# A change to a kernel

A Trainium2 kernel in raw Bass. Each change is traced through the code before it is run; then its result is given, and at the end why.

## The inputs

From the reference program:

~~~python
D_MODEL = 1024
BATCH = 1
SEQ = 128
DEPTH = 1
DEC_BATCH = 1
DEC_SEQ = 128
PAST_LEN = 128
GRID_W = 64
N_HEADS = 8
HEAD_K = D_MODEL // N_HEADS
HEAD_V = D_MODEL // N_HEADS
HGRN_K = N_HEADS * HEAD_K
HGRN_V = N_HEADS * HEAD_V
CHUNK = 16
CONV_DIM = D_MODEL // 2
CONV_WIDTH = 31
N_EXPERTS = 64
N_GROUPS = 8
TOPK_GROUPS = 4
TOP_K = 8
EXPERT_FF = 256
SHARED_FF = 256
ROUTED_SCALE = 2.5
N_MOD = 6
EPS = 1e-6
IN_COLS = 3 * HGRN_K + 2 * HGRN_V + 2 * CONV_DIM + 2 * D_MODEL
kernel_name = 'hybrid_hgrn2_conformer_moe_prefix_diffusion'
_drawn_inputs = setup_inputs
def setup_inputs(seed: int = 0) -> dict:
    key = jax.random.key(seed)
    ks = jax.random.split(key, 32)
    def nrm(k, shape, scale):
        return jax.random.normal(k, shape, jnp.float32) * scale
    d = D_MODEL
    return {
        'x_prompt': nrm(ks[0], (BATCH, SEQ, d), 1.0),
        'x_sample': nrm(ks[1], (DEC_BATCH, DEC_SEQ, d), 1.0),
        'state_hgrn': nrm(ks[2], (DEC_BATCH, DEPTH, 2, N_HEADS, HEAD_K, HEAD_V), 0.3),
        'c': nrm(ks[3], (DEC_BATCH, d), 1.0),
        'c_ctx': nrm(ks[4], (d,), 1.0),
        'w_ada': nrm(ks[5], (DEPTH, d, N_MOD * d), 0.5 * d ** -0.5),
        'b_ada': nrm(ks[6], (DEPTH, N_MOD * d), 0.02),
        'norm1_g': 1.0 + nrm(ks[7], (DEPTH, d), 0.02),
        'w_in': nrm(ks[8], (DEPTH, d, IN_COLS), d ** -0.5),
        'hgrn_lb_logits': nrm(ks[9], (DEPTH, 2, HGRN_K), 0.5),
        'hgrn_norm_g': 1.0 + nrm(ks[10], (DEPTH, HGRN_V), 0.02),
        'w_proj_hgrn': nrm(ks[11], (DEPTH, HGRN_V, d), HGRN_V ** -0.5),
        'conv_dw_w': nrm(ks[12], (DEPTH, CONV_WIDTH, CONV_DIM), CONV_WIDTH ** -0.5),
        'conv_dw_b': nrm(ks[13], (DEPTH, CONV_DIM), 0.02),
        'conv_norm_g': 1.0 + nrm(ks[14], (DEPTH, CONV_DIM), 0.02),
        'conv_norm_b': nrm(ks[15], (DEPTH, CONV_DIM), 0.02),
        'w_proj_conv': nrm(ks[16], (DEPTH, CONV_DIM, d), CONV_DIM ** -0.5),
        'w_out': nrm(ks[17], (DEPTH, d, d), d ** -0.5),
        'norm2_g': 1.0 + nrm(ks[18], (DEPTH, d), 0.02),
        'w_router': nrm(ks[19], (DEPTH, d, N_EXPERTS), d ** -0.5),
        'router_bias': nrm(ks[20], (DEPTH, N_EXPERTS), 0.01),
        'w_expert_gate_up': nrm(ks[21], (DEPTH, N_EXPERTS, d, 2 * EXPERT_FF), d ** -0.5),
        'w_expert_down': nrm(ks[22], (DEPTH, N_EXPERTS, EXPERT_FF, d), EXPERT_FF ** -0.5),
        'w_shared_gate_up': nrm(ks[23], (DEPTH, d, 2 * SHARED_FF), d ** -0.5),
        'w_shared_down': nrm(ks[24], (DEPTH, SHARED_FF, d), SHARED_FF ** -0.5),
        'final_norm_g': 1.0 + nrm(ks[25], (d,), 0.02),
    }
def setup_inputs(seed=0):
    import zlib
    import numpy as np
    out = dict(_drawn_inputs(seed))
    spreads = {}
    factors = {'state_hgrn': 8.0,
     'norm1_g': 2.875,
     'hgrn_norm_g': 6.231,
     'conv_dw_b': 19.177,
     'conv_norm_g': 29.614,
     'conv_norm_b': 37.912,
     'final_norm_g': 7.965,
     'norm2_g': 4.464,
     'router_bias': 3.184}
    for name, (base, spread) in spreads.items():
        noise = np.random.default_rng([zlib.crc32(name.encode()), seed]).standard_normal(out[name].shape)
        drawn = base * np.exp(spread * noise) if base else spread * noise
        out[name] = jnp.asarray(drawn.astype(out[name].dtype))
    for name, factor in factors.items():
        out[name] = (out[name] * factor).astype(out[name].dtype)
    return out
~~~

## The kernel

This version passes the check below. Parts that the changes do not touch are left out, as marked.

~~~python
from contextlib import ExitStack
import concourse.bass as bass
from concourse import mybir
from concourse.alu_op_type import AluOpType as ALU
ACT = mybir.ActivationFunctionType
F32 = mybir.dt.float32
F32R = mybir.dt.float32r
I32 = mybir.dt.int32
U32 = mybir.dt.uint32
AX = mybir.AxisListType.X
AXES = mybir.AxisListType.XY
P = 128
D = 1024
KD = D // P
NS = 2
T = NS * P
# ... lines 17 to 21 left out
EPS = 1e-6
# ... lines 23 to 76 left out
FIXED_LOADS = next(n for n, (expert, part) in enumerate(SINGLE_LOADS) if expert >= FIXED)
# ... lines 78 to 83 left out
assert len(RANK_OF) == RANKED and len(EXPERT_NO) == NE + 1 and FIXED_LOADS == 3 * NSLOT
# ... lines 85 to 91 left out
C_KEYCOL = C_KEY + NE
C_ALL = C_KEYCOL + 1
X_IOTA, X_RANK = 0, P + 1
# ... lines 95 to 101 stand in the diff
SCRATCH = 128
BASE = 16 * KB + SCRATCH + 128
class Own:
    def __init__(self, eng, sem):
        self.eng, self.sem, self.n = eng, sem, 0
# ... lines 107 to 110 left out
    def wait(self, n=None):
# ... lines 112 to 115 left out
def build(nc, A, outs):
    y_prompt, y_sample, new_state = outs
    ctx = ExitStack()
    with ctx:
        def at(name, kb, shape, dt=F32):
            return nc.alloc_sbuf_tensor_at(name, shape, dt, offset=BASE + int(kb * KB))
        def sem(name):
            return ctx.enter_context(nc.semaphore(name))
# ... lines 124 to 156 left out
        vec = at("vec", 194.5, [P, P])
        small = at("small", 195, [P, 256])
        ones = at("ones", 196, [P, P])
# ... lines 160 to 170 left out
        slot_dn = [at(f"slot_dn{i}", SLOT_PLACES[i][2], [P, 2, D]) for i in range(NSLOT)]
        shift_row = at("shift_row", 128, [P, NS, D])
# ... lines 173 to 193 left out
        e_row = at("e_row", 196.5, [P, NR + 4], I32)
        act_s = at("act_s", 180, [P, 2, T])
        sil_s = at("sil_s", 185, [P, 2, T])
# ... lines 197 to 205 stand in the diff
        def pb(name):
# ... lines 207 to 212 stand in the diff
            return small[:, lo:lo + n]
        gain1 = sm(16, 16)
        gain2 = sm(32, 16)
        lb = sm(48, 16)
        oml = sm(64, 16)
        csig = sm(80, 16)
        ssq = sm(96, 2)
        rms = sm(98, 2)
        ssq_c = sm(100, 2)
        rms_c = sm(102, 2)
        ssq_o = sm(104, 16)
        rms_o = sm(120, 16)
        mhalf = sm(136, 16)
        ms2 = sm(152, 2)
        rms2 = sm(154, 2)
# ... lines 228 to 239 stand in the diff
        s_init = sem("init_done")
        own_dve, own_act = sem("own_dve"), sem("own_act")
        lb_done, s_u1_fourth = sem("lower_bounds_done"), sem("u1_fourth_quarter_then_last_right_columns_loaded")
# ... lines 243 to 255 left out
        conv_done, mean_ready, cen_done, csq_done = map(sem, ("conv_done", "mean_ready", "centred", "conv_squared"))
        cvar_ready, cms_done, crms_done, cdiag_done = map(sem, ("cvar_ready", "cms_done", "crms_done", "cdiag_done"))
        cb_ready, cn_done, cs_done, cact_done = map(sem, ("conv_bcast_ready", "conv_normed", "conv_sig", "conv_act"))
        o_ready, o_squared, o_scaled = sem("o_ready"), sem("o_squared"), sem("o_scaled")
        oms_done, orms_done = sem("o_ms_done"), sem("o_rms_done")
        ob_ready, ob_used = sem("o_by_channel_ready"), sem("o_normed")
# ... lines 262 to 268 stand in the diff
        b_ready, b_copied = map(sem, ("router_shift_ready", "router_shift_copied"))
        lg_done, inv_rms2_done, diag_inv_done = sem("logits_done"), sem("inverse_rms_done"), sem("inverse_rms_diag_done")
        h_hi_done = sem("h2_hi_done")
        sg_ready, sg_done, su_ready, act_s_done = map(sem, ("shared_gate_ready", "shared_silu_done", "shared_up_ready", "shared_act_done"))
        lg_ready, lg_sig, lg_mask = sem("logits_ready"), sem("scores_done"), sem("mask_done")
        shared_done = sem("shared_down_done")
        s_x1_kept, s_x1_back = sem("x1_stored"), sem("x1_loaded")
# ... lines 276 to 282 stand in the diff
        items_ready, items_done = sem("items_ready"), sem("items_done")
        turn_weights_set = sem("weights_beside_identity")
        built, ga_ready, ga_evac, gbk_ready, gbk_evac = map(sem, ("built", "gather_a", "gather_a_evac", "gather_b", "gather_b_evac"))
        pt_ready, pt_evac = sem("sel_t_ready"), sem("sel_t_evac")
# ... lines 287 to 293 stand in the diff
        ADA = (2, 3, 0, 1, 4, 5, 6, 7, 8, 9, 10, 11)
        ADA_GROUPS = ((0, 1), (1, 1), (2, 2), (4, 8))
        ada_group_of = [g for g, (_, n) in enumerate(ADA_GROUPS) for _ in range(n)]
        ada_sums_at = [256 + 8 * ADA[first] for first, _ in ADA_GROUPS]
        ada_after = {name: (4 + n,) for n, name in enumerate(("u2", "q0", "zf0", "zb0", "q1", "zf1"))}
# ... lines 299 to 307 left out
        blocks.append(("pc", A["w_proj_conv"][0].rearrange("(k p) c -> p k c", p=P)))
        blocks += [(f"ph{j}", cols(A["w_proj_hgrn"][0], 512 * j)) for j in range(2)]
        blocks += [(f"wo{j}", cols(A["w_out"][0], 512 * j)) for j in range(2)]
# ... lines 311 to 313 left out
        number = {name: n for n, (name, _) in enumerate(blocks)}
# ... lines 315 to 319 left out
        for n, name in enumerate(("v0", "v1", "og0", "og1", "ga0", "ga1", "gb0", "gb1", "pc", "ph0", "ph1", "wo0")):
# ... lines 321 to 323 left out
        def loaded(eng, name):
            eng.wait_ge(s_w[place[name]], 16 * (in_place[place[name]].index(name) + 1))
# ... lines 326 to 379 left out
        def released(eng, name):
            if name in split[:apart]:
                eng.wait_ge(w_lo_done, 4 * split.index(name) + 4)
            elif name[:3] == "ada":
                eng.wait_ge(part_ready, ADA.index(int(name[3:])) + 1)
# ... lines 385 to 402 left out
        def halves(arr, level):
# ... lines 404 to 455 left out
        def _(sp):
            def load_block(name):
# ... lines 458 to 460 left out
                ks = slice(0, 4 if name == "u1" else tile_of(name).shape[1])
                sp.dma_start(tile_of(name)[:, ks, :], dict(blocks)[name][:, ks, :]).then_inc(s_w[place[name]], 16)
# ... lines 463 to 468 left out
            for s, x in enumerate((A["x_prompt"], A["x_sample"])):
                sp.dma_start(x_tok[:, s, :], x[0]).then_inc(s_x, 16)
            for name, _ in blocks[:-2]:
                load_block(name)
                if name in ("ada3", "ada1"):
                    ks, done = (slice(4, 6), s_u1_third) if name == "ada3" else (slice(6, 8), s_u1_fourth)
                    sp.dma_start(tile_of("u1")[:, ks, :], dict(blocks)["u1"][:, ks, :]).then_inc(done, 16)
                if name == "ada4":
                    sp.dma_start(consts[:, C_MASK:C_ALL], A["consts"][:, C_MASK:C_ALL]).then_inc(s_wr, 16)
                    sp.dma_start(dw[:, :, :].rearrange("p w c -> p (w c)"), A["columns"][:, R_ALL:R_ALL + CW * CC]).then_inc(s_wr, 16)
                    sp.dma_start(b_router[:, :], A["router_bias"].broadcast_to([P, NE])).then_inc(s_wr, 16)
# ... lines 480 to 483 left out
            sp.dma_start(s0[:, :, :], A["state_hgrn"][0, 0].rearrange("a h k v -> k (a h) v")).then_inc(s_s0, 16)
            sp.wait_ge(sh2_evac, 1)
            for s in range(NS):
                sp.dma_start(A["shift_rows"][s], mod_cols[s:NS * KD:NS, :]).then_inc(s_shift_kept, 16)
            released(sp, "pc")
            sp.dma_start(w_r[:, :, :], A["w_router"][0].rearrange("(k p) e -> p k e", p=P)).then_inc(s_wr, 16)
            sp.dma_start(consts_x[:, :], A["consts_x"]).then_inc(s_wr, 16)
# ... lines 491 to 504 left out
            for number in range(EARLY_CHUNKS, FIXED_LOADS):
                if number == 5:
                    load_block("wo1")
                    sp.wait_ge(o_ready, 4)
                    sp.wait_ge(s_shift_kept, 32)
                    for s in range(NS):
                        sp.dma_start(shift_row[:, s, :], A["shift_rows"][s:s + 1].rearrange("a k c -> a (k c)").broadcast_to([P, D])).then_inc(s_s0, 16)
# ... lines 512 to 521 left out
                if number == 19:
                    sp.wait_ge(s_x1_kept, 16)
                    sp.wait_ge(x1_sq, 5)
# ... lines 525 to 554 left out
            for step in range(PAIRED_STEPS[0], NSTEPS):
                if step == SHARED_STEP:
                    shared = EXPERT_NO["shared"]
                    freed(shared - NSLOT, 1)
                    sp.dma_start(slot_pair[shared % NSLOT][:, :, :].rearrange("p k f -> p (k f)"), A["w_shared_gate_up"][0].rearrange("(p k) f -> p (k f)", k=KD)).then_inc(s_part[shared % NSLOT][0], 16)
                    freed(shared - NSLOT, 2)
                    sp.dma_start(dn_tile(shared)[:, :, :], A["w_shared_down"][0].rearrange("(c p) d -> p c d", p=P)).then_inc(s_part[shared % NSLOT][2], 16)
# ... lines 562 to 576 left out
                for item in range(ITEMS_OF[step]):
                    expert = EXPERT_NO[step, item]
                    freed(expert - NSLOT, 2)
                    if expert in last_two:
                        load_down_part(expert, experts[item], 0, slice(0, D), s_part[expert % NSLOT][2])
                    else:
                        load_ranked(expert % NSLOT, 2, experts[item])
            for c0, loaded_part in ((0, s_last_left), (512, s_u1_fourth)):
                for expert, e in zip(last_two, experts[-2:]):
                    load_down_part(expert, e, 1, slice(c0, c0 + 512), loaded_part)
# ... lines 587 to 593 stand in the diff
                sp.wait_ge(dn_done, 2 * NSTEPS)
                with sp.Fori(NIT, NIT + XITERS) as i:
                    with sp.If(n > i * 4 - 4 * NIT):
                        for b in range(2):
# ... lines 598 to 601 left out
                            for part in range(3):
                                for item, e in enumerate(experts):
                                    load_ranked(extra_slot(b, item), part, e)
# ... lines 605 to 611 stand in the diff
        @block.gpsimd
        def _(pool):
            def rsqrt(out, in_, n):
                return nc.gpsimd.tensor_tensor(out, in_, mhalf[:, 0:n], ALU.pow)
# ... lines 616 to 618 left out
            nc.gpsimd.memset(ones[:, :], 1.0).then_inc(s_init, 1)
# ... lines 620 to 622 left out
            rsqrt(rms, ssq, 2).then_inc(rms_ready, 1)
            for half in range(2):
                pool.wait_ge(fk_done, 16 + 17 * half)
                c = slice(half * 4 * T, (half * 4 + 4) * T)
                nc.gpsimd.tensor_tensor(k_sum[:, c], qk[:, 2, c], qk[:, 3, c], ALU.add).then_inc(fk_done, 1)
            pool.wait_ge(cms_done, 1)
            rsqrt(rms_c, ssq_c, 2).then_inc(crms_done, 1)
            for g in range(4):
                pool.wait_ge(oms_done, g + 1)
                rsqrt(rms_o[:, 4 * g:4 * g + 4], ssq_o[:, 4 * g:4 * g + 4], 4).then_inc(orms_done, 1)
            for j in (1, 2):
                pool.wait_ge(x1_sq, j + 1)
                first = tmp[:, 0, :] if j == 1 else sq_sum[:, :]
                if j > 1:
                    pool.wait_ge(sq_summed, j - 1)
                nc.gpsimd.tensor_tensor(sq_sum[:, :], first, tmp[:, j % 2, :], ALU.add).then_inc(sq_summed, 1)
# ... lines 639 to 646 stand in the diff
            act.dma_start(consts[:, C_ID:C_MASK], A["consts"][:, C_ID:C_MASK]).then_inc(s_cst, 16)
            act.dma_start(vec[:, 0:R_ALL], A["columns"][:, 0:R_ALL]).then_inc(s_cst, 16)
            act.wait_ge(s_init, 1)
            nc.scalar.activation(small[:, 184:185], mhalf[:, 0:1], ACT.Sigmoid)
            def copy_partials(g):
                act.wait_ge(part_ready, sum(ADA_GROUPS[g]))
                nc.scalar.activation(tmp[:, g % 2, :], bank[4 + g % 2][:, :], ACT.Copy).then_inc(part_copied, 1)
            act.wait_ge(s_x, 32)
            for s in range(NS):
                own.mark(nc.scalar.activation(xn[:, s, :], x_tok[:, s, :], ACT.Square, accum_out=ssq[:, s:s + 1]))
            act.wait_ge(s_cst, 32)
            nc.scalar.activation(csig, vec[:, R_C:R_C + 16], ACT.Sigmoid).then_inc(c_sig, 1)
            for j in range(4):
                filled(act, f"xt{j}")
                nc.scalar.activation(x_t[:, 2 * j:2 * j + 2, :].rearrange("p k t -> p (k t)"), fill_bank(f"xt{j}")[:, :],
                                     ACT.Copy).then_inc(act_evac, 1)
            copy_partials(0)
            act.wait_ge(s_init, 3)
            for j in (1, 3):
                act.wait_ge(gain1_done, j + 1)
                filled(act, f"h{j}")
                for kk in range(2):
                    for s in range(NS):
                        k = 2 * j + kk
                        src = fill_bank(f"h{j}")[:, kk * T + s * P:kk * T + (s + 1) * P]
                        ins = nc.scalar.activation(x_gained[:, k, s * P:(s + 1) * P], src, ACT.Copy, scale=gain1[:, 2 * k + s:2 * k + s + 1])
# ... lines 673 to 675 left out
            def split_hi(n, quarters):
                loaded(act, split[n])
                for q in quarters:
# ... lines 679 to 687 left out
                    nc.scalar.activation(part_hi(n, q), tile_of(split[n])[:, :, q * P:(q + 1) * P], ACT.Copy).then_inc(w_hi_done, 1)
# ... lines 689 to 704 left out
            nc.scalar.activation(u1_part[:, :], bank[6][:, :], ACT.Copy).then_inc(u1_part_ready, 1)
# ... lines 706 to 719 left out
            for half in range(2):
                for j in range(2):
                    filled(act, f"q{half}", j)
                    nc.scalar.activation(heads(qk[:, 1, :], half, j), fill_bank(f"q{half}", j)[:, :], ACT.Copy).then_inc(act_evac, 1)
                    split_hi(split.index(f"q{half}") + 1, (2 * j, 2 * j + 1))
                for d, z in enumerate(("zf", "zb")):
                    for j in range(2):
# ... lines 727 to 729 left out
                        nc.scalar.activation(heads(qk[:, 2 + d, :], half, j), src, ACT.Sigmoid, scale=-1.0).then_inc(act_evac, 1)
# ... lines 731 to 734 left out
                        for hh in range(2):
# ... lines 736 to 738 left out
                            nc.scalar.activation(fg[:, d, c], fg[:, d, c], ACT.Identity, scale=oml[:, i:i + 1], bias=lb[:, i:i + 1]).then_inc(fk_done, 1)
                            nc.scalar.activation(qk[:, 2 + d, c], qk[:, 2 + d, c], ACT.Copy, scale=oml[:, i:i + 1]).then_inc(fk_done, 1)
            def mix_keys(level):
# ... lines 742 to 748 left out
                nc.scalar.activation(dst[:, :, 1, :], halves(qk[:, 3, :], level)[:, :, 1, :], ACT.Copy).then_inc(mix_done, 1)
# ... lines 750 to 752 left out
            for half in range(2):
                for s in range(NS):
                    filled(act, f"v{half}", s)
                    nc.scalar.activation(v_tok[:, s, half * 512:(half + 1) * 512], fill_bank(f"v{half}", s)[:, :], ACT.Copy).then_inc(act_evac, 1)
# ... lines 757 to 762 left out
            nc.scalar.activation(upad_row[:, 0:CC * T], conv[:, :, :].rearrange("p c t -> p (c t)"), ACT.Square).then_inc(csq_done, 1)
# ... lines 764 to 792 left out
            nc.scalar.activation(mod_cols[:, :], bank[7][0:NS * KD, 0:P], ACT.Copy).then_inc(sh2_evac, 1)
            act.wait_ge(cb_ready, 1)
            def squares(g):
# ... lines 796 to 798 left out
                nc.scalar.activation(tmp[:, g % 2, :], bank[4 + g][:, :], ACT.Square).then_inc(o_squared, 1)
# ... lines 800 to 804 left out
            def four_heads(name, dst, j):
                filled(act, name, j)
                nc.scalar.activation(dst[:, 4 * j:4 * j + 4, :].rearrange("p a b -> p (a b)"), fill_bank(name, j)[:, :], ACT.Copy).then_inc(act_evac, 1)
# ... lines 808 to 816 left out
            def normed_hi(g):
                act.wait_ge(ob_used, g + 1)
                nc.scalar.activation(o_hi[:, 2 * g:2 * g + 2, :], o_t[:, 2 * g:2 * g + 2, :], ACT.Copy).then_inc(o_hi_done, 1)
            def merged_hi(j):
                act.wait_ge(merged, j + 1)
                nc.scalar.activation(m_hi[:, 2 * j:2 * j + 2, :], ga[:, 2 * j:2 * j + 2, :], ACT.Copy).then_inc(m_hi_done, 1)
# ... lines 823 to 838 left out
            nc.scalar.activation(b_col, bank[6][0:NE, 0:NS], ACT.Copy).then_inc(b_copied, 1)
# ... lines 840 to 845 left out
            nc.scalar.activation(b_row[:, :], bank[6][:, 0:NS * NE], ACT.Copy).then_inc(b_copied, 1)
            for j in range(4):
                if j < 2:
                    split_hi(split.index("wo1"), (2 * j, 2 * j + 1))
                if j < 3:
# ... lines 851 to 853 left out
                    nc.scalar.activation(tmp[:, j % 2, :], x_t[:, 2 * j:2 * j + 2, :].rearrange("p k t -> p (k t)"), ACT.Square).then_inc(x1_sq, 1)
            act.wait_ge(x1_half, 1)
            nc.scalar.activation(tmp[:, 1, 0:T], x_t[:, 6, :], ACT.Square).then_inc(x1_sq, 1)
            evacuated(act, "wo1", 1)
            nc.scalar.activation(tmp[:, 1, T:2 * T], x_t[:, 7, :], ACT.Square).then_inc(x1_sq, 1)
            act.dma_start(A["x1"], x_t[:, :, :].rearrange("p k t -> p (k t)")).then_inc(s_x1_kept, 16)
# ... lines 860 to 862 left out
            for s in range(NS):
                nc.scalar.activation(diag_inv[:, s * P:(s + 1) * P], ident, ACT.Copy, scale=inv_rms2[:, s:s + 1]).then_inc(diag_inv_done, 1)
            for j in range(4):
                filled(act, "hr", j)
                s, hf = j // 2, j % 2
                src = fill_bank("hr", j)[:, :].rearrange("t (k p) -> t k p", k=KD)
                ps = slice(64 * hf, 64 * hf + 64)
                nc.scalar.activation(h_hi[:, s, :, ps], src, ACT.Copy, scale=rms2[:, s:s + 1]).then_inc(h_hi_done, 1)
            def gathered(part, n, src=bank[0]):
                act.wait_ge(ga_ready, n)
                nc.scalar.activation(xg[:, 2 * part:2 * part + 2, :].rearrange("p k n -> p (k n)"), src[:, :], ACT.Copy).then_inc(ga_evac, 1)
# ... lines 874 to 876 left out
            def gate(b, n):
# ... lines 878 to 880 left out
                nc.scalar.activation(act_t[:, :, :].rearrange("p c n -> p (c n)"), bank[2 + b][:, 0:2 * P], ACT.Copy).then_inc(t_evac, 1)
# ... lines 882 to 886 left out
            def result_hi(b, n, y_hi=y_hi):
                for h in range(2):
                    act.wait_ge(dn_done, n * 2 + (h + 1))
                    nc.scalar.activation(y_hi[h][:, :], bank[(3 - b, 2 + b)[h]][:, :], ACT.Copy).then_inc(hi_ready, 1)
            def weights_beside_identity(n):
# ... lines 892 to 896 left out
                src = comb_parts[:, :, FIRST_ITEM[n]:FIRST_ITEM[n] + items, :].rearrange("t s j p -> t s (j p)")
                nc.scalar.activation(dst, src.bitcast(F32), ACT.Copy).then_inc(turn_weights_set, 1)
            for n in range(NSTEPS):
# ... lines 900 to 905 stand in the diff
                if n == 0:
                    act.wait_ge(b_copied, 2)
                    act.wait_ge(lg_done, 1)
                    nc.scalar.activation(ident_r[:, :], ident, ACT.Copy).then_inc(shared_a_evac, 1)
                if n == SHARED_STEP - 1:
                    for part in (0, 2):
                        act.wait_ge(shared_a_ready, part // 2 + 1)
                        nc.scalar.activation(xg[:, 2 * part:2 * part + 2, :].rearrange("p k n -> p (k n)"), bank[0][:, :], ACT.Copy).then_inc(shared_a_evac, 1)
# ... lines 914 to 924 left out
            def extra_pair(b, i, more):
                gate(b, i * 2 + b)
                if b:
                    with act.If(more):
# ... lines 929 to 939 stand in the diff
            own = Own(dve, own_dve)
            V = nc.vector
            dve.wait_ge(own_act, 2)
            V.tensor_scalar(ssq, ssq, 1.0 / D, EPS, ALU.mult, ALU.add).then_inc(ssq_ready, 1)
            dve.wait_ge(s_cst, 32)
            dve.wait_ge(c_sig, 1)
            dve.wait_ge(s_pad, 1)
            V.tensor_tensor(c_pad[:, :, 14:14 + NS].rearrange("p k s -> p s k"), csig.rearrange("p (s k) -> p s k", s=NS),
                            vec[:, R_C:R_C + 16].rearrange("p (s k) -> p s k", s=NS), ALU.mult).then_inc(c_silu, 1)
            own.step(V.tensor_tensor(oml, vec[:, R_LB:R_LB + 16], vec[:, R_LB:R_LB + 16], ALU.subtract))
            own.step(V.tensor_scalar(oml, oml, 1.0, None, ALU.add))
            own.step(V.tensor_tensor(lb, oml, oml, ALU.subtract))
            V.tensor_scalar(oml, lb, -1.0, 1.0, ALU.mult, ALU.add).then_inc(lb_done, 1)
# ... lines 953 to 955 left out
            def modulation(j0, j1, ready, n):
# ... lines 957 to 959 left out
                for s in range(NS):
                    last = V.tensor_tensor(mod_v[:, j0:j1, s].rearrange("p (i c) -> p i c", c=4), sums[:, s],
                                           vec[:, R_BADA + j0:R_BADA + j1].rearrange("p (i c) -> p i c", c=4), ALU.add)
                    last.then_inc(mod_done, 1)
                dve.wait_ge(mod_done, n)
            def gains(dst, scale, gain):
                g = dst.rearrange("p (k s) -> p k s", s=NS)
                for s in range(NS):
                    own.step(V.scalar_tensor_tensor(g[:, :, s], mod_v[:, scale:scale + 8, s], 1.0, vec[:, gain:gain + 8], ALU.add, ALU.mult))
# ... lines 969 to 972 left out
            for j in (0, 2):
                modulation(8 + 2 * j, 12 + 2 * j, 1 + j // 2, 2 + j)
                for s in range(NS):
                    V.scalar_tensor_tensor(gain1.rearrange("p (k s) -> p k s", s=NS)[:, 2 * j:2 * j + 4, s], mod_v[:, M_SC1 + 2 * j:M_SC1 + 2 * j + 4, s], 1.0,
                                           vec[:, R_G1 + 2 * j:R_G1 + 2 * j + 4], ALU.add, ALU.mult).then_inc(gain1_done, 1)
# ... lines 978 to 1012 left out
            dve.wait_ge(s_wr, 48)
# ... lines 1014 to 1037 left out
            dve.wait_ge(s_wr, 48)
            def score_tiles(level, groups=range(4)):
                for g in groups:
# ... lines 1041 to 1044 left out
                    if level < 0:
                        V.copy_predicated(dst, ident.unsqueeze(1).broadcast_to([P, 4, P]).bitcast(U32), src).then_inc(sc_used, 1)
# ... lines 1047 to 1057 left out
            for c in range(CC):
                V.scalar_tensor_tensor(conv[:, c, :], bank[6][:, 0:T], -1.0 / (CC * P), conv[:, c, :], ALU.mult, ALU.add).then_inc(cen_done, 1)
# ... lines 1060 to 1070 left out
            for level in range(LEVELS):
# ... lines 1072 to 1086 left out
                V.tensor_tensor(kf[:, :, 0, :], kf[:, :, 0, :], tf[:, :, 1, 0:1].broadcast_to([P, nb, m]), ALU.mult).then_inc(k_done, 1)
                V.tensor_tensor(kb[:, :, 1, :], kb[:, :, 1, :], tb[:, :, 0, 0:1].broadcast_to([P, nb, m]), ALU.mult).then_inc(k_done, 1)
                V.tensor_tensor(qf[:, :, 1, :], qf[:, :, 1, :], tf[:, :, 0, 0:1].broadcast_to([P, nb, m]), ALU.mult).then_inc(q_done, 1)
                V.tensor_tensor(qb[:, :, 0, :], qb[:, :, 0, :], tb[:, :, 1, 0:1].broadcast_to([P, nb, m]), ALU.mult).then_inc(q_done, 1)
# ... lines 1091 to 1098 left out
                if level == 2:
                    dve.wait_ge(cvar_ready, 1)
                    V.tensor_scalar(ssq_c, bank[6][:, 256:258], 1.0 / (CC * P), EPS, ALU.mult, ALU.add).then_inc(cms_done, 1)
                if level == 3:
                    dve.wait_ge(crms_done, 1)
                    diag = tmp[:, 0, 0:T]
                    for s in range(NS):
                        V.tensor_scalar(diag[:, s * P:(s + 1) * P], ident, rms_c[:, s:s + 1], None, ALU.mult).then_inc(cdiag_done, 1)
                if level == 4:
# ... lines 1108 to 1111 left out
                    for c in range(CC):
                        V.tensor_scalar(conv[:, c, :], conv[:, c, :], vec[:, R_CNG + c:R_CNG + c + 1], vec[:, R_CNB + c:R_CNB + c + 1],
                                        ALU.mult, ALU.add).then_inc(cn_done, 1)
# ... lines 1115 to 1124 left out
            def mean_squares(g):
                dve.wait_ge(o_squared, g + 1)
                own.step(V.tensor_reduce(ssq_o[:, 4 * g:4 * g + 4], tmp[:, g % 2, :].rearrange("p (i c) -> p i c", i=4), AX, ALU.add))
                V.tensor_scalar(ssq_o[:, 4 * g:4 * g + 4], ssq_o[:, 4 * g:4 * g + 4], 1.0 / P, EPS, ALU.mult, ALU.add).then_inc(oms_done, 1)
# ... lines 1129 to 1215 left out
            dve.wait_ge(rms2_done, 1)
# ... lines 1217 to 1248 left out
            def h_rest(j):
                dve.wait_ge(h_hi_done, j + 1)
                s, hf = j // 2, j % 2
# ... lines 1252 to 1284 left out
            dve.wait_ge(s_wr, 80)
# ... lines 1286 to 1317 left out
            V.tensor_reduce(nxt[0:NE, 4:5], nxt[0:NE, 0:4], AX, ALU.add).then_inc(nx_done, 1)
# ... lines 1319 to 1339 left out
            def tables():
# ... lines 1341 to 1348 left out
                V.scalar_tensor_tensor(hotb[0:NE, RANKED:NR], hotb[0:NE, RANKED:NR], size[0:NE, 3:4], hot[0:NE, RANKED:NR], ALU.add, ALU.mult).then_inc(oh_done, 1)
# ... lines 1350 to 1373 left out
            for n in range(NSTEPS):
# ... lines 1375 to 1387 left out
                if b == 0:
# ... lines 1389 to 1391 left out
                    if n == 0:
# ... lines 1393 to 1397 left out
                        fixed_comb, fixed_part = comb[:, :, fixed_e:fixed_e + FIXED_IN_MIX], slice(0, FIXED_IN_MIX)
                        ranked_comb, ranked_part = comb_i[:, :, 0:RANKED], slice(FIXED_IN_MIX, NPARTS)
                        own.mark(V.tensor_copy(comb_parts[:, :, fixed_part, 0], fixed_comb))
                        own.step(V.tensor_copy(comb_parts[:, :, ranked_part, 0], ranked_comb))
                        V.tensor_copy(turn_rhs[:, TURN_ITEMS:TURN_ITEMS + P], ident).then_inc(items_done, 1)
# ... lines 1403 to 1419 left out
            def extra_pair(b, i, more):
# ... lines 1421 to 1423 left out
                        gathered_next(i)
                        transposed(0, i * 2 + 3, EXTRA_SLOTS)
                else:
# ... lines 1427 to 1433 stand in the diff
                for k in (4 * h + 2 * j, 4 * h + 2 * j + 1):
                    y = y_acc[h][j][:, (k % 2) * T + s * P:(k % 2) * T + (s + 1) * P]
# ... lines 1436 to 1457 stand in the diff
            def gathered_first():
                gathered_next(NIT - 1)
# ... lines 1460 to 1462 left out
        def _(pe):
# ... lines 1464 to 1471 left out
            pe.wait_ge(s_cst, 32)
            def to_channels(name, src, j):
                b = open_fill(*name)
                for kk in range(2):
                    for s in range(NS):
                        k = 2 * j + kk
                        ins = nc.tensor.transpose(b[:, kk * T + s * P:kk * T + (s + 1) * P], src[:, s, k * P:(k + 1) * P], ident)
# ... lines 1479 to 1498 left out
            pe.wait_ge(s_x, 32)
# ... lines 1500 to 1539 left out
            def project_split(name, x_hi, x_lo, hi_done, lo_done, late=False, after=None):
                n = split.index(name)
                for q in range(4):
# ... lines 1543 to 1547 left out
                    for ks in (range(0, 6), range(6, 8)):
                        if late and q == 0:
                            pe.wait_ge(hi_done, 3 + ks[0] // 6)
                            pe.wait_ge(lo_done, 3 + ks[0] // 6)
# ... lines 1552 to 1631 left out
            pe.wait_ge(s_u1_third, 16)
# ... lines 1633 to 1760 left out
            def gained_to_tokens(j):
                s, hf = j // 2, j % 2
# ... lines 1763 to 1765 left out
            def add_shift(j):
                s, hf = j // 2, j % 2
# ... lines 1768 to 1851 left out
            mm(bank[4][:, NE:2 * NE], ones[:, :], mask[:, 0, :], start=False, stop=True).then_inc(cnt_ready, 1)
# ... lines 1853 to 1884 left out
            def item_tables():
# ... lines 1886 to 1893 left out
                mm(bank[6][0:1, 5 * NR:5 * NR + 1], nxt[0:NE, 4:5], ones[0:NE, 0:1], start=True, stop=True).then_inc(items_ready, 1)
# ... lines 1895 to 2004 left out
            for n in range(NSTEPS):
# ... lines 2006 to 2037 left out
                    turn_step(n + 1)
                if n < NSTEPS - 1:
# ... lines 2040 to 2057 stand in the diff
                gather_next(NIT - 1)
                turn(0, extra_weights(0))
                with pe.Fori(NIT, NIT + XITERS) as i:
                    with pe.If(n_extra > i * 4 - 4 * NIT):
                        for b in range(2):
# ... lines 2063 to 2074 left out
                            for h in range(2):
                                pe.wait_ge(y_ready, i * 4 + (2 * b + h + 1))
                                for j in range(2):
# ... lines 2078 to 2085 stand in the diff
    out = np.zeros((P, C_ALL), np.float32)
    out[:, C_ID:C_ID + P] = n[:, None] == n
    for level in range(LEVELS):
# ... lines 2089 to 2128 left out
~~~

## The check

Each version is built for the chip and then run in the instruction-level simulator with its race detector on. The run must end, and the outputs must be finite and agree with the reference within bounds. A version can fail by a data race, a semaphore race, a deadlock, NaN or inf, wrong values, a read of memory that it has not written, or a refusal by the build. The simulator fills memory that was never written with NaN and refuses most reads of bytes that still belong to an earlier tile.

## Change 1, to the kernel above

~~~diff
--- before.py
+++ after.py
@@ -95,7 +95,8 @@
 X_ALL = X_RANK + NR
 R_C, R_BADA, R_G1, R_G2, R_HG, R_LB = 0, 16, 64, 72, 80, 88
 R_DWB, R_CNG, R_CNB = 104, 108, 112
-R_ALL = 116
+R_FG = 116
+R_ALL = 124
 Q0, V0, ZF0, ZB0, OG0, U0, GZ0 = 0, 1024, 2048, 3072, 4096, 5120, 6144
 M_SH1, M_SC1, M_GT1, M_SH2, M_SC2, M_GT2 = 0, 8, 16, 24, 32, 40
 KB = 1024
@@ -197,9 +198,9 @@
         ident_r = at("ident_r", 192.5, [P, P], F32R)
         diag_inv = at("diag_inv", 176, [P, T])
         fin = at("fin", 64, [P, NS, D])
-        fin_sq = at("fin_sq", 32, [P, NS, D])
+        sq_c = at("sq_c", 32, [P, KD, T])
         res_c = at("res_c", 24, [P, KD, T])
-        fin_g = at("fin_g", 120, [P, D])
+        diag_fin = at("diag_fin", 120, [P, KD, P])
         x1_back = at("x1_back", 16, [P, KD, T])
         sq_sum = at("sq_sum", 178, [P, 512])
         rt = at("rt", 197, [P, 2048])
@@ -207,6 +208,8 @@
             return ctx.enter_context(nc.psum_tensor(name, [P, 512], F32))
         bank = [pb(f"bank{i}") for i in range(8)]
         y_acc = [[bank[4 + 2 * h + j] for j in range(2)] for h in range(2)]
+        RESIDUALS = [(0, 0, 0), (1, 0, 0), (0, 0, 1), (0, 1, 0), (0, 1, 1), (1, 0, 1), (1, 1, 0), (1, 1, 1)]
+        SQUARES = [(0, slice(0, 4), 3), (0, slice(4, 8), 5), (1, slice(0, 4), 6), (1, slice(4, 6), 7), (1, slice(6, 8), 8)]
         x2_tok = [[bank[2 * h + s] for h in range(2)] for s in range(NS)]
         ident = consts[:, C_ID:C_ID + P]
         def sm(lo, n):
@@ -228,12 +231,11 @@
         inv_rms2 = sm(164, 2)
         b_col = small[0:NE, 166:168]
         u1_bias = sm(168, 8)
-        ssqf_h = sm(186, 4)
         ssqf = sm(156, 2)
         rmsf = sm(158, 2)
         nwork = small[0:1, 162:163].bitcast(I32)
         mod_v = mod[:, :, :]
-        s_x, s_cst, s_u1_third, s_s0, s_wr = map(sem, ("x_and_final_gain_loaded", "identity_sums_and_columns_loaded", "u1_third_quarter_loaded", "s0_then_shift_rows_loaded", "constants_taps_router_and_routing_consts_loaded"))
+        s_x, s_cst, s_u1_third, s_s0, s_wr = map(sem, ("x_loaded", "identity_sums_and_columns_loaded", "u1_third_quarter_loaded", "s0_then_shift_rows_loaded", "constants_taps_router_and_routing_consts_loaded"))
         gain1_done, u1_bias_ready, u1_part_ready = map(sem, ("gain1_done", "u1_bias_ready", "u1_bias_rows_made_then_copied"))
         s_w = [sem(f"ring_loaded{i}") for i in range(4)]
         s_part = [[sem(f"slot{i}_{part}_loaded") for part in ("first_half_or_both", "second_half", "down")] for i in range(NSLOT)]
@@ -262,7 +264,7 @@
         o_hi_done, o_lo_done, m_hi_done, m_lo_done = map(sem, ("o_hi_done", "o_lo_done", "merged_hi_done", "merged_lo_done"))
         s_state = sem("state_stored")
         merged = sem("merged")
-        x1_half, x1_sq, ssq2_ready, ms2_done, rms2_done = sem("x1_channel_block_6_done"), sem("x1_squared"), sem("ssq2_ready"), sem("ms2_done"), sem("rms2_done")
+        x1_half, x1_sq, ssq2_ready, ms2_done, rms2_done = sem("x1_channel_block_6_done"), sem("x1_squared"), sem("x1_then_x2_squares_summed"), sem("x1_then_x2_mean_square_done"), sem("x1_then_x2_rms_done")
         shared_a_ready, shared_b_ready = sem("shared_input_a_ready"), sem("shared_input_b_ready")
         shared_a_evac, shared_b_evac = sem("identity_then_shared_input_a_copied"), sem("shared_input_b_copied")
         g_done = sem("x1_times_gain_done")
@@ -276,7 +278,7 @@
         sq_summed, x2_ready = sem("x1_squares_summed"), sem("x2_by_token_ready")
         s_last_left = sem("last_two_down_rows_left_columns_loaded")
         sh2_ready, sh2_evac = sem("shift2_ready"), sem("shift2_evac")
-        s_shift_kept = sem("shift2_stored")
+        s_shift_kept, diag_fin_done = sem("shift2_stored"), sem("final_gain_on_diagonals")
         cnt_ready, nx_done, end_ready, oh_done = map(sem, ("count_ready", "weights_then_extra_items_done", "end_ready", "onehot_done"))
         pt1_ready, pt1_copied = sem("post_ready"), sem("post_copied")
         hot_done, order_ready, order_done = sem("ranked_onehot_done"), sem("expert_order_ready"), sem("expert_order_done")
@@ -287,7 +289,7 @@
         gu_done, sil_ready, act_ready = sem("gu_halves_done"), sem("sil_ready"), sem("act_ready")
         t_ready, t_evac = sem("act_t_ready"), sem("act_t_evac")
         dn_done, hi_ready, y_ready = sem("dn_halves_done"), sem("y_hi_ready"), sem("y_split_ready")
-        y_done, x2_c_done, sqf_done, f_ssq, f_rms, out_done, s_out = map(sem, ("y_done", "x2_by_channel_done", "x2_squared", "final_ssq", "final_rms", "out_done", "stored"))
+        y_done, x2_c_done, sqf_done, left_done, right_done, s_out = map(sem, ("y_done", "x2_by_channel_done", "x2_squared", "left_half_done", "right_half_done", "stored"))
         def cols(w, c0):
             return w.rearrange("(k p) c -> p k c", p=P)[:, :, c0:c0 + 512]
         w_ada, w_in = A["w_ada"][0], A["w_in"][0]
@@ -587,7 +589,6 @@
             for part in (1, 2):
                 freed(max(expert for expert in EXPERT_AT if expert % NSLOT == FINAL_SLOT), part)
             sp.dma_start(x1_back[:, :, :].rearrange("p k t -> p (k t)"), A["x1"]).then_inc(s_x1_back, 16)
-            sp.dma_start(fin_g[:, :], A["final_norm_g"].rearrange("(a d) -> a d", a=1).broadcast_to([P, D])).then_inc(s_x, 16)
             sp.wait_ge(items_done, 2)
             n = sp.value_load(nwork, min_val=0, max_val=NX)
             with sp.If(n > 0):
@@ -605,7 +606,7 @@
             for s, out in enumerate((y_prompt, y_sample)):
                 for hf in range(2):
                     c = slice(hf * 512, (hf + 1) * 512)
-                    sp.wait_ge(out_done, 2 * s + hf + 1)
+                    sp.wait_ge((left_done, right_done)[hf], s + 1)
                     sp.dma_start(out[0][:, c], fin[:, s, c]).then_inc(s_out, 16)
             sp.wait_ge(s_state, 16)
             sp.wait_ge(s_out, 64)
@@ -639,8 +640,8 @@
             pool.wait_ge(ms2_done, 1)
             rsqrt(rms2, ms2, 2).then_inc(rms2_done, 1)
             for s in range(NS):
-                pool.wait_ge(f_ssq, s + 1)
-                rsqrt(rmsf[:, s:s + 1], ssqf[:, s:s + 1], 1).then_inc(f_rms, 1)
+                pool.wait_ge(ms2_done, 1 + s + 1)
+                rsqrt(rmsf[:, s:s + 1], ssqf[:, s:s + 1], 1).then_inc(rms2_done, 1)
         @block.scalar
         def _(act):
             own = Own(act, own_act)
@@ -900,6 +901,9 @@
                 if FIXED_STEPS <= n + 1 < NSTEPS:
                     weights_beside_identity(n + 1)
                 if n == NSTEPS - 1:
+                    for k in range(KD):
+                        ins = nc.scalar.activation(diag_fin[:, k, :], ident, ACT.Copy, scale=vec[:, R_FG + k:R_FG + k + 1])
+                    ins.then_inc(diag_fin_done, 1)
                     act.wait_ge(items_done, 2)
                     n_extra = act.value_load(nwork, min_val=0, max_val=NX)
                 gate(n % 2, n)
@@ -929,11 +933,15 @@
                         gathered_next(i)
                 result_hi(b, i * 2 + b, y_hi_x)
             def finish():
+                for s, ks, pairs in SQUARES:
+                    ts = slice(s * P, (s + 1) * P)
+                    act.wait_ge(x2_c_done, pairs)
+                    nc.scalar.activation(sq_c[:, ks, ts], res_c[:, ks, ts], ACT.Square, scale=1.0 / 32).then_inc(sqf_done, 1)
                 for s in range(NS):
-                    for hf in range(2):
-                        j = 2 * s + hf
-                        act.wait_ge(x2_ready, j + 1)
-                        nc.scalar.activation(fin_sq[:, s, hf * 512:(hf + 1) * 512], x2_tok[s][hf][:, :], ACT.Square, scale=1.0 / 32, accum_out=ssqf_h[:, j:j + 1]).then_inc(sqf_done, 1)
+                    act.wait_ge(rms2_done, 1 + s + 1)
+                    act.wait_ge(x2_ready, 2 * s + 2)
+                    nc.scalar.activation(fin[:, s, 512:D], x2_tok[s][1][:, :], ACT.Copy, scale=rmsf[:, s:s + 1]).then_inc(right_done, 1)
+            assert D == 32 * 32
             extras(act, n_extra, lambda: gathered_next(NIT - 1), extra_pair, finish)
         @block.vector
         def _(dve):
@@ -1427,7 +1435,6 @@
                     transposed(1, i * 2 + 2, EXTRA_SLOTS, (None, sel_t_x))
                     extra_one_hots(i * 4 + (RANKED - 4 * NIT + 4))
                 result_lo(b, i * 2 + b, y_hi_x, y_lo_x)
-            assert D == 32 * 32
             def residual(h, j, s):
                 ts = slice(s * P, (s + 1) * P)
                 dve.wait_ge(y_done, 2 * h + j + 1)
@@ -1436,22 +1443,18 @@
                     ins = V.scalar_tensor_tensor(res_c[:, k, ts], y, mod_v[:, M_GT2 + k, s:s + 1], x1_back[:, k, ts], ALU.mult, ALU.add)
                 ins.then_inc(x2_c_done, 1)
             def mean_square(s):
-                dve.wait_ge(sqf_done, 2 * s + 2)
-                V.scalar_tensor_tensor(ssqf[:, s:s + 1], ssqf_h[:, 2 * s:2 * s + 1], EPS, ssqf_h[:, 2 * s + 1:2 * s + 2], ALU.add, ALU.add).then_inc(f_ssq, 1)
-            def final_norm(s, halves=range(2)):
-                dve.wait_ge(f_rms, s + 1)
-                dve.wait_ge(s_x, 48)
-                for hf in halves:
-                    c = slice(hf * 512, (hf + 1) * 512)
-                    V.scalar_tensor_tensor(fin[:, s, c], x2_tok[s][hf][:, :], rmsf[:, s:s + 1], fin_g[:, c], ALU.mult, ALU.mult).then_inc(out_done, 1)
+                dve.wait_ge(ssq2_ready, 3 + s + 1)
+                V.tensor_scalar(ssqf[:, s:s + 1], y_acc[0][s][:, 0:1], EPS, None, ALU.add).then_inc(ms2_done, 1)
+            def final_norm(s):
+                dve.wait_ge(rms2_done, 1 + s + 1)
+                dve.wait_ge(x2_ready, 2 * s + 1)
+                V.tensor_scalar(fin[:, s, 0:512], x2_tok[s][0][:, :], rmsf[:, s:s + 1], None, ALU.mult).then_inc(left_done, 1)
             def finish():
                 dve.wait_ge(s_x1_back, 16)
-                for s in range(NS):
-                    for h in range(2):
-                        for j in range(2):
-                            if (s, h, j) == (1, 1, 1):
-                                mean_square(0)
-                            residual(h, j, s)
+                for n, (s, h, j) in enumerate(RESIDUALS):
+                    if n == len(RESIDUALS) - 1:
+                        mean_square(0)
+                    residual(h, j, s)
                 final_norm(0)
                 mean_square(1)
                 final_norm(1)
@@ -2040,18 +2043,36 @@
                     down(n)
             n_extra = pe.value_load(nwork, min_val=0, max_val=NX)
             last_down()
+            def to_tokens(s, ks):
+                for k in ks:
+                    if k % 2 == 0:
+                        pe.wait_ge(x2_c_done, RESIDUALS.index((s, k // 4, k // 2 % 2)) + 1)
+                    ins = mm(x2_tok[s][k // 4][:, (k % 4) * P:(k % 4 + 1) * P], res_c[:, k, s * P:(s + 1) * P], diag_fin[:, k, :], start=True, stop=True)
+                    if k % 4 == 3:
+                        ins.then_inc(x2_ready, 1)
+            def squares_summed(n):
+                s, ks, pairs = SQUARES[n]
+                pe.wait_ge(sqf_done, n + 1)
+                for k in range(KD)[ks]:
+                    ins = mm(y_acc[0][s][:, 0:1], sq_c[:, k, s * P:(s + 1) * P], ones[:, 0:1], start=(k == 0), stop=(k == KD - 1))
+                if k == KD - 1:
+                    ins.then_inc(ssq2_ready, 1)
             def finish():
                 for h in range(2):
                     pe.wait_ge(y_ready, 2 * NSTEPS - 1 + h)
                     for j in range(2):
                         scatter(sel_t[(NSTEPS - 1) % 2], h, j, y_hi, y_lo, last=True).then_inc(y_done, 1)
-                for s in range(NS):
-                    for k in range(KD):
-                        if k % 2 == 0:
-                            pe.wait_ge(x2_c_done, 4 * s + k // 2 + 1)
-                        ins = nc.tensor.transpose(x2_tok[s][k // 4][:, (k % 4) * P:(k % 4 + 1) * P], res_c[:, k, s * P:(s + 1) * P], ident)
-                        if k % 4 == 3:
-                            ins.then_inc(x2_ready, 1)
+                pe.wait_ge(diag_fin_done, 1)
+                to_tokens(0, range(0, 4))
+                squares_summed(0)
+                to_tokens(0, range(4, 8))
+                squares_summed(1)
+                to_tokens(1, range(0, 4))
+                squares_summed(2)
+                to_tokens(1, range(4, 6))
+                squares_summed(3)
+                squares_summed(4)
+                to_tokens(1, range(6, 8))
             with pe.If(n_extra < 1):
                 finish()
             with pe.Else():
@@ -2078,8 +2099,8 @@
                                     scatter((sel_t[0], sel_t_x)[b], h, j, y_hi_x, y_lo_x)
                 finish()
 INPUTS = ["x_prompt", "x_sample", "state_hgrn", "w_ada", "w_in", "w_proj_hgrn", "w_proj_conv", "w_out", "w_router",
-          "router_bias", "w_expert_gate_up", "w_expert_down", "w_shared_gate_up", "w_shared_down", "final_norm_g"]
-COLUMNS = ["c_ctx", "c", "b_ada", "norm1_g", "norm2_g", "hgrn_norm_g", "hgrn_lb_logits", "conv_dw_b", "conv_norm_g", "conv_norm_b", "conv_dw_w"]
+          "router_bias", "w_expert_gate_up", "w_expert_down", "w_shared_gate_up", "w_shared_down"]
+COLUMNS = ["c_ctx", "c", "b_ada", "norm1_g", "norm2_g", "hgrn_norm_g", "hgrn_lb_logits", "conv_dw_b", "conv_norm_g", "conv_norm_b", "final_norm_g", "conv_dw_w"]
 def constants():
     import numpy as np
     n = np.arange(P)
~~~

### Trace

1. The hunks in order.
- Column map: `R_FG = 116`, `R_ALL = 124`.
- SBUF: `fin_sq` becomes `sq_c` (32 KB, 8 KB). `fin_g` becomes `diag_fin` (120 KB, 4 KB).
- Tables `RESIDUALS` and `SQUARES` are new. `ssqf_h` goes.
- Semaphores: `ssq2_ready`, `ms2_done` and `rms2_done` also serve x2. `diag_fin_done`, `left_done` and `right_done` are new. `f_ssq`, `f_rms` and `out_done` go.
- SP: the `fin_g` load goes, and the output waits change.
- Pool: the final rsqrt moves to `ms2_done`/`rms2_done`.
- ACT: writes `diag_fin` in the last step, then squares by channel and scales the right halves.
- DVE: new residual order, mean square from PSUM, left halves only.
- PE: matmuls by `diag_fin` replace the transposes, and ones-matmuls sum the squares into banks 4 and 5.
- `INPUTS`/`COLUMNS`: `final_norm_g` moves.

2. Do the columns land where they are read? `conv_norm_b` holds 112..115, and `COLUMNS` puts `final_norm_g` (1024/128 = 8 columns) next, at 116..123. `vec` is `[P, P]`, so 124 columns fit. The taps load starts at the symbolic `R_ALL`, and `conv_dw_w` still follows. ACT waits `act.wait_ge(s_cst, 32)` before any read of `vec`. The only printed use of `final_norm_g` as an input of its own was the removed load, along with `dve.wait_ge(s_x, 48)`; remaining printed `s_x` waits are 32, met by two loads.

3. Number the residuals (s,h,j): 1=(0,0,0), 2=(1,0,0), 3=(0,0,1), 4=(0,1,0), 5=(0,1,1), 6=(1,0,1), 7=(1,1,0), 8=(1,1,1). Residual (s,h,j) writes k = 4h+2j and the next. Does each square wait for its inputs? s=0, k 0..3 needs 1 and 3: waits 3. s=0, k 4..7 needs 4 and 5: waits 5. s=1, k 0..3 needs 2 and 6: waits 6. k 4,5 needs 7, and k 6,7 needs 8. All five entries match.

4. `to_tokens` waits `RESIDUALS.index(...) + 1`. For s=0: k=0 waits 1, k=2 waits 3, k=4 waits 4, k=6 waits 5. For s=1: 2, 6, 7, 8. DVE alone increments `x2_c_done`, so each value fixes which residuals are finished.

5. Can the engines block each other? DVE does residuals 1..7, then `mean_square(0)`. That needs `squares_summed(1)`, hence `sqf_done` 2 and `x2_c_done` 5, already given. PE has by then passed `to_tokens(0, ...)`, which needs at most 5. Residual 8 follows; PE's `squares_summed(4)` waits `sqf_done` 5, which ACT gives after `x2_c_done` 8. ACT begins its output loop only after all five squares; none of those depends on the loop. Pool's rsqrt for s=0 needs only the first mean square. No cycle appears.

6. PSUM: is the sum written into a bank still being read? s=0 uses bank 4, column 0; residuals 1 and 2 read bank 4, and `sqf_done` 1 follows `x2_c_done` 3. s=1 uses bank 5; residuals 3 and 6 read it, and `sqf_done` 3 follows 6. The scatters into both banks are earlier in PE's queue and ended with `y_done`. DVE's read of bank 4 in `mean_square(0)` comes after the group's last matmul increments `ssq2_ready`; PE does not touch bank 4 again. Bank 5 is alike.

7. Does interleaving break the accumulation? The Trainium skill's PSUM page says a `first_mm` clears bits over its own bank and quadrants only. Between k=3 and k=4 of s=0 PE starts groups in bank 2; between the parts of s=1, in bank 3. Bank 4 gets `start` once at k=0, bank 5 likewise. In the token banks each `start=True` clears bits, not data, and later matmuls write other columns, so four blocks survive together.

8. Token banks: `x2_tok` is 0,2 for s=0 and 1,3 for s=1, written in the order 0,2,1,3 as the transposes were, after the same scatters and `x2_c_done` 1. `x2_ready` reaches 1..4 in that order. DVE waits 1 and 3 (`2 * s + 1`), ACT waits 2 and 4. A bank is finished before it is read, and no bank has both readers.

9. Arithmetic: `res_c.T @ diag` gives x2[t,c]·g[c], fp32 in both operands. Square with scale 1/32 gives x²/1024, so the ones-matmul gives the mean; EPS is added once and rsqrt taken. Scaling by `rmsf` yields the normed row with gain. `[P,1]` outputs and a single PSUM input are legal for DVE, and ACT's per-partition scale on PSUM input is already used.

10. Shared semaphores: Pool waits `ms2_done` 1, then 2 and 3; `rms2_done` goes 1, 2, 3. DVE's earlier `dve.wait_ge(rms2_done, 1)` precedes the new ones. The base of 3 in `ssq2_ready, 3 + s + 1` rests on increments in left-out lines; no printed line contradicts it.

11. `diag_fin` at 120..124 KB: who else owns those bytes? The old gain load there followed `freed(...)` for FINAL_SLOT on SP. ACT now writes before the last `gate`, without that wait. If 120 KB were that slot's down part and its last expert ran late, PE could still be reading. Slot places and the slot's last step are left out. A 24 KB slot at 16..40 would explain `x1_back`, `res_c` and `sq_c` together and leave 120 outside, but that is inference. The extras start after the write, and the old gain had to survive them in the same bytes. PE's read is closed by `pe.wait_ge(diag_fin_done, 1)`; ACT is strict FIFO, so the increment on the eighth copy covers the others.

12. `sq_c` at 32..40 may now be written while scatters 3 and 4 run, since it needs only `y_done` 2; `fin_sq` came after all scatters. Whether `y_hi`, `y_lo` or `sel_t` lies there is left out. `fin` is written after `x2_ready`, later than all scatters.

13. Output: SP waits `left_done` or `right_done` at s+1, each with one producer and half. Every output is stored after its write.

14. No printed line fails. The riskiest access is ACT's earlier write of `diag_fin`; its reader is closed by `diag_fin_done`, while the earlier tenant of the bytes is unseen. The forecast is a pass, with a data race at 120 KB or 32 KB as the likeliest alternative.

Verdict before the run: it passes the check (chance of passing: 73 in 100).

### Result

The version passed the check.

## Why change 1 passed

A near version failed with a data race:

~~~text
PsumBankConflict: PSUM bank conflict (core 0): PE WRITE(bank4) and the earlier DVE READ(bank4) both use PSUM bank 4, partitions 0-31, and nothing orders them: the earlier instruction is DVE instruction #757 and engine PE is only synchronized with DVE instructions through #751.
[cut]
~~~

From that version to this one:

~~~diff
--- before.py
+++ after.py
@@ -209,5 +209,6 @@
         bank = [pb(f"bank{i}") for i in range(8)]
         y_acc = [[bank[4 + 2 * h + j] for j in range(2)] for h in range(2)]
-        SQUARES = [(0, slice(0, 4), 2), (0, slice(4, 8), 4), (1, slice(0, 4), 6), (1, slice(4, 6), 7), (1, slice(6, 8), 8)]
+        RESIDUALS = [(0, 0, 0), (1, 0, 0), (0, 0, 1), (0, 1, 0), (0, 1, 1), (1, 0, 1), (1, 1, 0), (1, 1, 1)]
+        SQUARES = [(0, slice(0, 4), 3), (0, slice(4, 8), 5), (1, slice(0, 4), 6), (1, slice(4, 6), 7), (1, slice(6, 8), 8)]
         x2_tok = [[bank[2 * h + s] for h in range(2)] for s in range(NS)]
         ident = consts[:, C_ID:C_ID + P]
@@ -1444,5 +1445,5 @@
             def mean_square(s):
                 dve.wait_ge(ssq2_ready, 3 + s + 1)
-                V.tensor_scalar(ssqf[:, s:s + 1], y_acc[0][0][:, s * P:s * P + 1], EPS, None, ALU.add).then_inc(ms2_done, 1)
+                V.tensor_scalar(ssqf[:, s:s + 1], y_acc[0][s][:, 0:1], EPS, None, ALU.add).then_inc(ms2_done, 1)
             def final_norm(s):
                 dve.wait_ge(rms2_done, 1 + s + 1)
@@ -1451,10 +1452,8 @@
             def finish():
                 dve.wait_ge(s_x1_back, 16)
-                for s in range(NS):
-                    for h in range(2):
-                        for j in range(2):
-                            if (s, h, j) == (1, 1, 1):
-                                mean_square(0)
-                            residual(h, j, s)
+                for n, (s, h, j) in enumerate(RESIDUALS):
+                    if n == len(RESIDUALS) - 1:
+                        mean_square(0)
+                    residual(h, j, s)
                 final_norm(0)
                 mean_square(1)
@@ -2048,5 +2047,5 @@
                 for k in ks:
                     if k % 2 == 0:
-                        pe.wait_ge(x2_c_done, 4 * s + k // 2 + 1)
+                        pe.wait_ge(x2_c_done, RESIDUALS.index((s, k // 4, k // 2 % 2)) + 1)
                     ins = mm(x2_tok[s][k // 4][:, (k % 4) * P:(k % 4 + 1) * P], res_c[:, k, s * P:(s + 1) * P], diag_fin[:, k, :], start=True, stop=True)
                     if k % 4 == 3:
@@ -2056,5 +2055,5 @@
                 pe.wait_ge(sqf_done, n + 1)
                 for k in range(KD)[ks]:
-                    ins = mm(y_acc[0][0][:, s * P:s * P + 1], sq_c[:, k, s * P:(s + 1) * P], ones[:, 0:1], start=(k == 0), stop=(k == KD - 1))
+                    ins = mm(y_acc[0][s][:, 0:1], sq_c[:, k, s * P:(s + 1) * P], ones[:, 0:1], start=(k == 0), stop=(k == KD - 1))
                 if k == KD - 1:
                     ins.then_inc(ssq2_ready, 1)
~~~

The easiest place to break is reusing banks 4 and 5 for sums of squares while DVE may still read them in `residual`. Both samples read bank 4: `(0, 0, 0)` and `(1, 0, 0)`. `RESIDUALS` puts these first and second, and `SQUARES` makes the first square wait for `x2_c_done` 3. PE's `pe.wait_ge(sqf_done, n + 1)` therefore puts its first bank 4 write after both reads. Bank 5 is read by residuals 3 and 6, and its first sum follows 6.

The near version ran all of sample 0 first, so `(1, 0, 0)` came fifth, while the first square waited for 2. At two instructions per residual, "only synchronized with DVE instructions through #751" fits the end of residual 2, and #757 is then likely the second read of residual 5, in bank 4.

Both sums also sat in bank 4 there, so `mean_square(0)` could meet the second sample's writes (not run). `y_acc[0][s]` separates them.

The rule comes from the message and the Trainium skill's PSUM page: two engines on one bank and quadrant need an order, even at different columns.

The trace in hindsight. The forecast was right. Step 6 decided it: residuals 1 and 2 read bank 4 before `sqf_done` 1, and residuals 3 and 6 read bank 5 before `sqf_done` 3. Steps 3 and 4 supply the counts, which recount correctly.



Steps 10, 11 and 12 rested on left-out lines: the base of 3 in `ssq2_ready`, the earlier owner of 120 KB, and what lies at 32 KB. The "24 KB slot at 16..40" was a guess. For the simulated run the pass settles these doubts under the checker; it shows nothing about a chip.

To carry over. When a change reuses a PSUM bank for a new matmul result, list every other engine's read of that bank, in all columns, and check that the writer's wait covers the last of them in that engine's actual issue order.
